# A change to a kernel

A Trainium2 kernel in raw Bass. Each change is traced through the code before it is run; then its result is given, and at the end why.

## The inputs

From the reference program:

~~~python
D_MODEL = 1024
BATCH = 1
SEQ = 512
DEPTH = 2
CHUNK = 64
N_MIXERS = 2
N_A = (DEPTH + 1) // 2
N_B = DEPTH // 2
D_RNN = D_MODEL
RG_BLOCKS = 4
RG_BW = D_RNN // RG_BLOCKS
CONV_W = 4
RG_C = 8.0
SB_HEADS = 16
SB_HEAD_DIM = D_MODEL // SB_HEADS
Q_BLOCK = 128
D_FF = int(math.ceil(8 * D_MODEL / 3 / 256) * 256)
RMS_EPS = 1e-6
DEPTH_2 = 1
GRID_W = 64
HEAD_DIM = 64
NA_HEADS = 8
NA_KH_MAX = 8
NA_KW = 16
NA_QBLK = 16
NA_BAND = 2 * NA_KW
NA_W = NA_HEADS * HEAD_DIM
GQA_HEADS = 8
GQA_KV_HEADS = 2
GQA_QBLK = 128
ROPE_THETA = 10000.0
GQA_Q_W = GQA_HEADS * HEAD_DIM
GQA_KV_W = GQA_KV_HEADS * HEAD_DIM
MEM_TOKENS = 256
MEM_HEADS = 4
MEM_HEAD_DIM = 128
MEM_W = MEM_HEADS * MEM_HEAD_DIM
N_BRANCH = 3
BRANCH_WIDTH = 512
GATE_W = N_BRANCH * D_MODEL
IN_W = 3 * NA_W + GQA_Q_W + 2 * GQA_KV_W + MEM_W + GATE_W
N_EXPERTS = 16
EC_CAPACITY_FACTOR = 2
D_FF_EXPERT = 1024
LN_EPS = 1e-5
DN_ALPHA = (2 * DEPTH_2) ** 0.25
DN_BETA = (8 * DEPTH_2) ** -0.25
NEG_INF = -1e30
def setup_inputs(seed=0):
    out = dict(first_inputs(seed))
    for name, value in second_inputs(seed + 1).items():
        if name != "x":
            out[name + "_2"] = value
    return out
def setup_inputs(seed=0):
    import zlib
    import numpy as np
    out = dict(_drawn_inputs(seed))
    spreads = {}
    factors = {'norm_mix_g': 2.92,
     'a_b_r': 8.0,
     'a_b_i': 8.0,
     'b_gate_2': 8.0,
     'na_rpb_2': 29.273,
     'gqa_q_gain_2': 8.0,
     'gqa_k_gain_2': 8.0,
     'ln2_b_2': 2.75}
    for name, (base, spread) in spreads.items():
        noise = np.random.default_rng([zlib.crc32(name.encode()), seed]).standard_normal(out[name].shape)
        drawn = base * np.exp(spread * noise) if base else spread * noise
        out[name] = __import__('jax').numpy.asarray(drawn.astype(out[name].dtype))
    for name, factor in factors.items():
        out[name] = (out[name] * factor).astype(out[name].dtype)
    return out
~~~

## The kernel

This version passes the check below. Parts that the changes do not touch are left out, as marked.

~~~python
import math
from collections import namedtuple
from contextlib import ExitStack
import numpy as np
import concourse.bass as bass
from concourse import mybir
F = mybir.dt.float32
R = mybir.dt.float32r
B16 = mybir.dt.bfloat16
ALU = mybir.AluOpType
ACT = mybir.ActivationFunctionType
AX = mybir.AxisListType
T = 512
D = 1024
DC = 8
FF = 2816
FH = 11
ALPHA = 2.0 ** 0.25
RMS_EPS = 1e-6
LN_EPS = 1e-5
NRAW = 6
NSPL = 3
AHEAD = 2
NE = 16
CAP = 64
NEARLY = 10
NRING = 15
NGATE = 4
NWARM = 21
VEC = {}
# ... lines 31 to 36 left out
NVEC = _at
CST = {}
# ... lines 39 to 43 left out
NCST = _at
NORMS = (("gmix", 0), ("gffn", 0), ("gmix", 8), ("gffn", 8), ("gfin", 0))
OFF = (0, 512, 1024, 896)
WID = (512, 384, 256, 128)
BAND = (0, 8, 24, 32)
class Signal:
    def __init__(self, sem, known, step=1):
        self.sem, self.known, self.step, self.n, self.at = sem, known, step, 0, {}
    def did(self, *event):
        self.n += self.step
        self.at[event] = self.n
        return self.sem, self.step
    def also(self, *event):
        self.at[event] = self.n
    def __call__(self, *event):
        return self.sem, self.known[event] if self.known is not None else 1
Group = namedtuple("Group", "units total n rhs fresh k0")
Part = namedtuple("Part", "u first tiles ends")
class Order:
    def __init__(self):
        self.steps, self.units, self.groups = [], [], {}
        self.bank, self.before = {}, {}
        self.free, self.freed = list(range(8)), {}
    def add(self, *step):
        self.steps.append(step)
    def claim(self, *key):
        b = self.free.pop(0)
        self.bank[key], self.before[key] = b, self.freed.get(b)
    def release(self, key, signal, *event):
        b = self.bank[key]
        assert b not in self.free
        self.freed[b] = (signal, event)
        self.free.append(b)
    def only(self, *which):
        self.free = list(which)
    def unit(self, name, idx, tiles):
        self.units.append((name, idx, tiles))
        return len(self.units) - 1
    def group(self, key, units, rhs, fresh=False, n=T, k0=0):
        parts = [u if isinstance(u, Part) else Part(self.unit(*u), 0, u[2], True) for u in units]
        self.groups[key] = Group(parts, sum(p.tiles for p in parts), n, rhs, fresh, k0)
        self.claim(*key)
    def tiles(self, key, k0, k1):
        g, k = self.groups[key], 0
        for p in g.units:
            a, b = max(k, k0), min(k + p.tiles, k1)
            if a < b:
                if a == k and p.first == 0:
                    self.add("split", p.u + AHEAD)
                self.add("mm", key, a, b)
            k += p.tiles
    def lin(self, key, units, rhs, fresh=False, n=T, k0=0):
        self.group(key, units, rhs, fresh, n, k0)
        self.tiles(key, 0, self.groups[key].total)
    def lin_steps(self, key, units, rhs, done, fresh=False, n=T, size=4):
        self.group(key, units, rhs, fresh, n)
        total = self.groups[key].total
        for k in range(0, total, size):
            self.tiles(key, k, min(k + size, total))
            if k + size >= total:
                done()
            yield
    def last(self, key):
        return "g", *key
def step(gen, n=1):
    for _ in range(n):
        if gen is not None:
            next(gen, None)
def finish(gen):
    for _ in gen:
        pass
def rglru_order(o):
    def x(c):
        o.lin(("x", c), [("win", (8 + c,), 8)], "h")
    def x_scaled(c):
        o.add("x_scaled", c)
        o.release(("x", c), "scaled", "x", c)
    def gates(n):
        u = len(o.units)
        o.units.append(("wri", (n,), 8))
        o.add("split", u + AHEAD)
        for p in range(2):
            for w in range(2):
                o.claim("ri", n, p, w)
        o.add("gates", n, u)
    def sigmoid(n, p, w):
        o.add("sigmoid", n, p, w)
        o.release(("ri", n, p, w), "gate", "ri", n, p, w)
    def sigmoids(n):
        for p in range(2):
            for w in range(2):
                sigmoid(n, p, w)
    def gt(c):
        o.lin(("gt", c), [("win", (c,), 8)], "h")
    def gelu_in(c):
        o.add("gelu_in", c // 2, c % 2)
        o.release(("gt", c), "scaled", "gt", c)
    def scan(n):
        o.add("gelu", n)
        o.add("scan", n)
    def out(c, last):
        key = ("out", 0, c, "last") if last else ("out", 0, c)
        add_x(o, key, c)
        if last or c > 3:
            o.add("high", 1, c)
            o.add("low", 1, c)
# ... lines 150 to 153 left out
    o.group(("x", 0), halves, "h", True)
    for c in range(DC):
        o.add("high", 0, c)
        o.add("low", 0, c)
        if c < 2:
            o.add("split", c)
    o.tiles(("x", 0), 0, 8)
    o.add("squares")
    x(1)
    rest(o, 0)
    x(2)
    o.add("lam", 0)
    x_scaled(0)
    x_scaled(1)
    o.add("taps", 0)
    o.add("lam", 1)
    x(3)
    o.add("x_high", 0)
    o.add("taps", 1)
    o.add("x_low", 0)
# ... lines 174 to 193 left out
    for n in range(1, 4):
# ... lines 195 to 203 left out
            o.add("x_high", c)
            x_scaled(c + 1)
            o.add("x_low", c)
            sigmoid(n, 0, 0)
            o.add("taps", c + 1)
            for p, w in ((0, 1), (1, 0), (1, 1)):
                sigmoid(n, p, w)
        else:
            gates(n)
            scan(n - 1)
            sigmoids(n)
            o.add("scan_out", n - 1)
        gt(2 * n)
        if n < 3:
            o.add("x_high", c + 1)
            o.add("x_low", c + 1)
        o.add("decay", n)
        o.add("decay_in", n, 0)
        gelu_in(2 * n)
        gt(2 * n + 1)
        o.add("decay_in", n, 1)
        o.add("decay_root", n)
        gelu_in(2 * n + 1)
    for c in range(4):
        o.lin(("out", 0, c), [("wout", (c, slice(None), slice(0, 6)), 6)], "y", fresh=c == 0)
        if c == 0:
            scan(3)
            o.add("scan_out", 3)
        out(c, False)
    u = o.unit("wout", (slice(0, 4), slice(None), slice(6, 8)), 8)
    for c in range(4):
        o.lin(("out", 0, c, "last"), [Part(u, 2 * c, 2, c == 3)], "y", fresh=c == 0, k0=6)
        out(c, True)
    for c in range(4, DC):
        o.lin(("out", 0, c), [("wout", (c,), 8)], "y")
        out(c, False)
def rest(o, n):
    o.claim("rs", n)
    o.add("rest", n)
    o.release(("rs", n), "root", "rs", n)
def add_x(o, key, c, mul=1.0):
    o.add("add_x", key, c, mul)
    o.release(key, "xup", *key)
# ... lines 247 to 269 left out
                def done(c=c, i=i):
                    if c == 0 and i == 0:
                        rest(o, 2)
                    o.add("qkv", c, i)
                    o.release(("qkv", c, i), "scaled", "qkv", c, i)
# ... lines 275 to 281 left out
            def done(c=c):
                add_x(o, ("out", 1, c), c)
# ... lines 284 to 290 left out
    def natural(c):
        o.claim("vn", c)
        o.add("vn", c)
        o.release(("vn", c), "turned", "vn", c)
    def values(c):
        o.claim("val", c)
        o.add("values", c)
        o.add("heads", c)
        o.release(("val", c), "lo", "o", c)
# ... lines 300 to 335 left out
def mixer2_order(o):
# ... lines 337 to 347 left out
    def claim_out(*key):
        b = 6 + oring[0] % 2
        oring[0] += 1
        o.bank[key], o.before[key] = b, obank[b]
    def release_out(key, signal, *event):
        obank[o.bank[key]] = (signal, event)
    def natural(key):
        o.claim(*key)
        o.add("natural", key)
        o.release(key, "turned", *key)
    def gate(g, d, size=4):
        def done():
            o.add("gate2", g, d)
            o.release(("gate", g, d), "scaled", "gate", g, d)
        gates.add((g, d))
        yield from o.lin_steps(("gate", g, d), [("w2", (22 + 8 * g + d,), 8)], "h", done, size=size)
    def branch(g, d, size=4):
        def done():
            o.add("branch", g, d)
            o.release(("br", g, d), "gated", "br", g, d)
        if (g, d) not in gates:
            yield from gate(g, d, size)
        yield from o.lin_steps(("br", g, d), [("wbr", (g, d), 4)], ("yp", g), done, fresh=d == 0, size=size)
    def branches(g, size=4):
        for d in range(DC):
            yield from branch(g, d, size)
    def mem_query(h):
        def done():
            if h == 0:
                rest(o, 4)
                o.add("final_x")
            started[0] = h
            o.add("qm", h)
            o.release(("qm", h), "scaled", "qm", h)
        yield from o.lin_steps(("qm", h), [("w2", (18 + h,), 8)], "h", done, fresh=h == 0)
    def staged(groups, work, counts, lag=2):
        units = [(g, u) for g in groups for u in range(g["n"])]
        then = None
        for i in range(len(units) + lag):
            if i < len(units):
                g, u = units[i]
                while u == 0 and not g["there"]():
                    step(work)
                g["score"](u, i % 3)
            step(work, counts[i % len(counts)])
            if then:
                then()
            then = None
            if i >= lag:
                g, u = units[i - lag]
                then = g["turn"](u, (i - lag) % 3)
        if then and lag == 1:
            step(work)
            then()
            then = None
        finish(work)
        if then:
            then()
    finish(mem_query(0))
    o.add("mem_halves")
    finish(mem_query(1))
    for h in range(4):
        o.lin(("mk", h), [("wmkv", (h,), 8)], "mem", fresh=h == 0, n=256)
        o.add("mk", h)
        o.release(("mk", h), "scaled", "mk", h)
        if h:
            natural(("mvn", h - 1))
        o.lin(("mv", h), [("wmkv", (4 + h,), 8)], "mem", n=256)
        o.add("mv", h)
        o.release(("mv", h), "scaled", "mv", h)
    natural(("mvn", 3))
    def mem_head(h):
        def score(u, k):
            key = ("ms", h, u)
            o.claim(*key)
            o.add("mem_score", h, u, k)
            o.release(key, "prob", *key)
        def turn(u, k):
            key = ("mt", h, u)
            o.claim(*key)
            o.add("mem_turn", h, u, k)
            o.release(key, "turn", *key)
            def values():
                claim_out("mo", h)
                o.add("mem_values", h)
                release_out(("mo", h), "lo", "b", 8 + h)
            return values if u == 3 else None
        return {"n": 4, "there": lambda: started[0] >= h, "score": score, "turn": turn}
    def rope(name, tile, size=4):
        def done():
            o.add("rope_a", name)
            o.release(("rope", name), "scaled", "rope", name)
        yield from o.lin_steps(("rope", name), [("w2", (tile,), 8)], "h", done, size=size)
        o.claim("rope_n", name)
        o.add("rope_b", name)
        o.release(("rope_n", name), "root", "rope", name)
        yield
        if size == 4:
            yield
        o.claim("rope_s", name)
        o.add("rope_c", name)
        o.release(("rope_s", name), "roped", "sin", name)
        there.add(name)
        yield
    def values_gq():
        def done():
            o.add("vg")
            o.release(("vg",), "scaled", "vg")
        yield from o.lin_steps(("vg",), [("w2", (17,), 8)], "h", done)
        natural(("vgn",))
    def mem_work():
        kg, vg = rope("k", 16), values_gq()
        step(kg, 1)
        yield
        step(kg, 1)
        yield
        step(kg, 1)
        step(vg, 1)
        yield
        step(vg, 1)
        yield
        yield from mem_query(2)
        q0 = rope("q0", 12)
        finish(kg)
        finish(vg)
        step(q0, 1)
        yield
        step(q0, 1)
        yield
        yield from mem_query(3)
        for i in range(NGATE):
            step(q0, 1)
            yield from gate(2, i)
        finish(q0)
    staged([mem_head(h) for h in range(4)], mem_work(), [1])
    def gqa_pair(c):
        def score(u, k):
            for y in range(2):
                o.claim("gs", c, u, y)
            o.add("gqa_score", c, u)
            for y in range(2):
                o.release(("gs", c, u, y), "prob", "gs", c, u, y)
        def turn(u, k):
            for y in range(2):
                o.claim("gt2", c, u, y)
            o.add("gqa_turn", c, u)
            for y in range(2):
                o.release(("gt2", c, u, y), "turn", "gt2", c, u, y)
            def values():
                if u == 0:
                    claim_out("go", c)
                o.add("gqa_values", c, u)
                if u == 3:
                    release_out(("go", c), "lo", "b", 4 + c)
            return values
        return {"n": 4, "there": lambda: f"q{c}" in there, "score": score, "turn": turn}
# ... lines 504 to 506 left out
                def done(name=name):
                    o.add(name, c)
                    o.release((name, c), "scaled", name, c)
# ... lines 510 to 517 left out
        def score(u, k):
            for y in range(2):
                o.claim("ns", c, u, y)
            o.add("na_score", c, u)
            for y in range(2):
                o.release(("ns", c, u, y), "masked", "ns", c, u, y)
# ... lines 524 to 531 left out
            def values():
                if u == 0:
                    claim_out("no", c)
                o.add("na_values", c, u)
                if u == 3:
                    release_out(("no", c), "lo", "b", c)
            return values
        return {"n": 4, "there": lambda: ("na", c) in there, "score": score, "turn": turn, "qkv": project}
    na_pairs = [na_pair(c) for c in range(4)]
    def gqa_work():
        br = branches(2, 2)
        for c in range(1, 4):
            q = rope(f"q{c}", 12 + c, 2)
            for w in "qqqqbbqbbbbqbb" if c == 1 else "qqqqbbqbbbbqbbbbbb":
                step(q if w == "q" else br)
                yield
        yield from br
        yield from na_pairs[0]["qkv"]()
    def na_work():
        br = branches(1, 2)
        for c in range(1, 4):
            q = na_pairs[c]["qkv"]()
            for w in "qqqqqqqqqqqqbbbbqqbbbbbbbb":
                step(q if w == "q" else br)
                yield
        yield from br
    staged([gqa_pair(c) for c in range(4)], gqa_work(), [4, 3], 1)
    o.add("na_bias", 1)
    for u in range(1, 4):
        o.add("na_mask", 0, u)
    o.add("na_bias", 2)
    staged(na_pairs, na_work(), [5], 1)
    for b in (6, 7):
        o.freed[b] = obank[b]
    o.only(*range(8))
    for d in range(DC):
        finish(branch(0, d))
        o.add("merged", d)
    for tb in range(4):
        for h in range(2):
            o.claim("mix", tb, h)
    o.add("residual")
    us = []
    for k in range(DC):
        us.append(o.unit("w2o", (slice(None), slice(None), k), 8))
        o.add("split", us[k] + AHEAD)
# ... lines 578 to 581 left out
    def block(tb, *between):
        for k in range(5, DC):
            o.add("mix", k, us[k], (tb,))
            for f, a in between:
                if a == k:
                    f()
        o.add("stat", 0, tb)
        o.add("norm", 0, tb)
        for h in range(2):
            o.release(("mix", tb, h), *(("lnx", "x", 0, tb), ("ln", "x", 0, tb))[h])
    def turned(tb):
        def run():
            for h in range(2):
                o.claim("xt", tb, h)
            o.add("x_turn", tb)
            o.release(("xt", tb, 0), "xnat", tb)
            o.release(("xt", tb, 1), "route", "xt", tb)
        return run
    def logits(tb):
        return lambda: o.add("logits", tb)
# ... lines 602 to 624 left out
    def gather(q, d):
        o.claim("ga", q, d)
        o.add("gather", q, d)
        o.release(("ga", q, d), "xs", q, d)
    def scatter(i, *tbs):
        for tb in tbs:
            for h in range(2):
                o.claim("sc", i, tb, h)
                o.add("scatter", i, tb, h)
                o.release(("sc", i, tb, h), "xup", "sc", i, tb, h)
    def carry(tb):
        for h in range(2):
            o.claim("fin", tb, h)
        o.add("carry", tb)
# ... lines 639 to 688 left out
    for tb in range(4):
# ... lines 690 to 693 left out
    def out_turned(tb):
        done = 2 * tb + 2
        for c in (2 * tb, 2 * tb + 1):
            o.claim("ot", c)
        for c in range(done):
            for b in range(tb + 1):
                if b == tb or c >= 2 * tb:
                    o.add("out_turn", c, b)
            if tb == 3:
                o.add("out", c)
    def normed(tb):
        o.add("norm", 1, tb)
        o.release(("fin", tb, 0), "lnx", "x", 1, tb)
        o.release(("fin", tb, 1), *(("lnx", "x", 1, tb, 1) if tb < 3 else ("ln", "x", 1, tb)))
        out_turned(tb)
    for tb in range(4):
# ... lines 710 to 713 left out
def whole_order():
    o = Order()
    rglru_order(o)
    ffn_order(o, 0, 2)
    sb_order(o)
    ffn_order(o, 1, 4)
    us = mixer2_order(o)
    o.n_dense = len(o.units)
    experts_order(o, us)
    return o
def program(nc, I, OUT, plan, stop=None):
    o = whole_order()
    S = {}
    with ExitStack() as ctx:
        def sb(name, shape, dt=F, cx=None):
            return (cx or ctx).enter_context(nc.sbuf_tensor(name, shape, dt))
        def signal(name, step=1):
            S[name] = Signal(ctx.enter_context(nc.semaphore("s_" + name)), plan[name] if plan is not None else None, step)
            return S[name]
        PS = ctx.enter_context(nc.psum_tensor("PS", [128, 8, 512], F))
        X = sb("X", [128, DC, T])
        V = sb("V", [128, NVEC])
        C = sb("C", [128, NCST])
        LC = sb("LC", [128, 16])
        WRT = sb("WRT", [128, DC, NE])
        AF = sb("AF", [128, 4 * NE])
        PO = sb("PO", [128, 4 * NE])
        SM = sb("SM", [128, 16])
        LB = sb("LB", [128, 16])
        dense = ExitStack()
        RS = sb("RS", [128, T], F, dense)
        ST = sb("ST", [128, T], F, dense)
        SQ = sb("SQ", [128, 2, T], F, dense)
        SA = sb("SA", [128, T], F, dense)
        HH = sb("HH", [128, DC, T], R, dense)
        HL = sb("HL", [128, DC, T], R, dense)
        RAW = [sb(f"RAW{i}", [128, 1024], F, dense) for i in range(NRAW)]
        WH = [sb(f"WH{i}", [128, 1024], R, dense) for i in range(NSPL)]
        WL = [sb(f"WL{i}", [128, 1024], R, dense) for i in range(NSPL)]
        GX = sb("GX", [128, 2, T], F, dense)
# ... lines 754 to 757 left out
        YH = sb("YH", [128, DC, T], R, ph)
        YL = sb("YL", [128, DC, T], R, ph)
        XB = [sb(f"XB{i}", [128, T + 4], F, ph) for i in range(2)]
        XC = [sb(f"XC{i}", [128, T], F, ph) for i in range(4)]
        XCH = [sb(f"XCH{i}", [128, T], R, ph) for i in range(4)]
        XCL = [sb(f"XCL{i}", [128, T], R, ph) for i in range(4)]
        GG = [sb(f"GG{i}", [128, T], F, ph) for i in range(2)]
        RI = [sb(f"RI{i}", [128, 2, T], F, ph) for i in range(2)]
        pa = ExitStack()
        ON = sb("ON", [128, 128], F, pa)
        WM = sb("WM", [128, T], R, pa)
        pa.close()
        TA = [sb(f"TA{i}", [128, 3, T], F, ph) for i in range(2)]
# ... lines 771 to 781 left out
        OH = sb("OH", [128, DC, T], R, ph)
        OL = sb("OL", [128, DC, T], R, ph)
        QK = [sb(f"QK{i}", [128, 3, T], F, ph) for i in range(2)]
        VN = [sb(f"VN{i}", [128, T], F, ph) for i in range(2)]
        ZP = [sb(f"ZP{i}", [128, 1280], F, ph) for i in range(2)]
        WT = [sb(f"WT{i}", [128, 1280], F, ph) for i in range(2)]
        IB = sb("IB", [128, 256], B16, ph)
        ph.close()
        ph = ExitStack()
        YP = [sb(f"YP{i}", [128, 2, 4, T], R, ph) for i in range(2)]
        ACC = sb("ACC", [128, DC, T], F, ph)
        HB = sb("HB", [128, 24], F, ph)
        pa = ExitStack()
        AT = sb("AT", [128, 4, T], F, pa)
        pm = ExitStack()
        MKV = sb("MKV", [128, 4, 2, 256], F, pm)
        QM = sb("QM", [128, 2, T], F, pm)
        pk = ExitStack()
        VT = sb("VT", [128, 2, 256], F, pk)
        pk.close()
        PM = [sb(f"PM{i}", [128, 256], F, pm) for i in range(3)]
        PT = [sb(f"PT{i}", [128, 2, T], F, pm) for i in range(2)]
        pm.close()
        pg = ExitStack()
        PG = [sb(f"PG{i}", [128, T], F, pg) for i in range(4)]
        GT2 = [sb(f"GT2{i}", [128, 4, 128], F, pg) for i in range(4)]
        pg.close()
        pn = ExitStack()
        BM = [None] * 4
        NV, BI = [None] * 2, [None] * 2
        for i in (1, 2, 3):
            BM[i] = sb(f"BM{i}", [128, 2, 256], F, pn)
        NV[1] = sb("NV1", [128, 1024], F, pn)
        BI[1] = sb("BI1", [128, 2, 384], F, pn)
        sb("gqa_end", [128, 768], F, pn)
        NB = sb("NB", [128, 4, 256], F, pn)
# ... lines 818 to 822 left out
        GH = sb("GH", [128, DC, T], R, ph)
        GL = sb("GL", [128, DC, T], R, ph)
# ... lines 825 to 828 left out
        XF = sb("XF", [128, 4, D], F, pa)
        pa.close()
        XL = sb("XL", [128, 4, D], R, px)
        early = [sb(f"SL{i}", [128, 2048], F, px) for i in range(3)]
        XH = sb("XH", [128, 4, D], R, px)
        pa = ExitStack()
        WK = sb("WK", [16, T], F, pa)
# ... lines 836 to 838 left out
        XS = sb("XS", [128, DC, 256], F, px)
        PE = sb("PE", [128, 4, 256], R, px)
        GT = [sb("GT0", [128, T], R, px), None]
# ... lines 842 to 844 left out
        HG = sb("HG", [128, D], F, px)
        HT = sb("HT", [128, DC, 128], F, px)
# ... lines 847 to 853 left out
        YOH = sb("YOH", [128, D], R, px)
        YOL = sb("YOL", [128, D], R, px)
        GT[1] = sb("GT1", [128, T], R, px)
        SL = early + late + once
        assert CST["bones"] + 2048 <= CST["iota"] and len(early) == NEARLY and len(SL) == NRING + 2
        BN = sb("BN", [128, 4, 2, 6], F, px)
        MV = sb("MV", [128, 4, 2], F, px)
        SD = sb("SD", [128, 3, 4], F, px)
        GA = sb("GA", [128, 8], F, px)
        T8 = sb("T8", [16, 8], F, px)
        IR = sb("IR", [128, 128], R, px)
        px.close()
        d_vec, d_cst, d_out = signal("d_vec", 16), signal("d_cst", 16), signal("d_out", 16)
        d_x = [signal(f"d_x{i}", 16) for i in range(DC)]
# ... lines 868 to 872 left out
        whs, hi, sq, root, gate, soft, prob, turn, silu, yout, xnat, lnx = (signal(n) for n in (
            "whs", "hi", "sq", "root", "gate", "soft", "prob", "turn", "silu", "yout", "xnat", "lnx"))
        wlo, summed, lo, rsv, scaled, conv, xup, turned, stick, smax, masked, gated, roped, route, xs, mul, ln = (
            signal(n) for n in ("wlo", "summed", "lo", "rsv", "scaled", "conv", "xup", "turned", "stick", "smax",
                                "masked", "gated", "roped", "route", "xs", "mul", "ln"))
        sa, pool, acc, xnl = (signal(n) for n in ("sa", "pool", "acc", "xnl"))
        def vec(n, i=0):
            return V[:, VEC[n] + i:VEC[n] + i + 1]
        def cst(n, a=0, w=128):
            return C[:, CST[n] + a:CST[n] + a + w]
        ident, ones, bones, anti = cst("ident"), cst("ones"), cst("bones"), cst("anti")
        MF = AT[:, :, :].rearrange("p a (b n) -> p (a b) n", n=256)
        MMH = YP[1][:, 0, :, :].rearrange("p a (b n) -> p (a b) n", n=256)
        MML = YP[1][:, 1, :, :].rearrange("p a (b n) -> p (a b) n", n=256)
        NQ = [AT[:, 2 - 2 * i:4 - 2 * i, :] for i in range(2)]
        KG, VG = AT[:, 0, :], AT[:, 1, :]
        ZG = [AT[:, 2, :], AT[:, 3, :]]
        ROPE = {"k": KG, "q0": ZG[0], "q1": ZG[1], "q2": ZG[0], "q3": ZG[1]}
        NT = [t[:, :].rearrange("p (j n) -> p j n", n=128) for t in (ST, SA)]
        units, nu = o.units, len(o.units)
        def rows(tb, h):
            return X[:, 4 * h:4 * h + 4, 128 * tb:128 * tb + 128]
        def bank(*key):
            return PS[:, o.bank[key], :]
        def by_row(t):
            return t.rearrange("p (r c i) -> p r c i", r=8, c=4)
        def by_column(t):
            return t.rearrange("p (c n) -> p c n", c=4)[:, :, ::-1].rearrange("p c (r i) -> p r c i", i=16)
        def window(cb, t):
            return t.rearrange("p (r w) -> p r w", r=8)[:, :, BAND[cb]:BAND[cb] + 32]
        def heads_bank(h):
            return PS[:, 3 * h:3 * h + 3, :].rearrange("p a b -> p (a b)")
        def freed(*key):
            name, event = o.before[key]
            return S[name](*event)
        def slot(i):
            if i in (NEARLY, NEARLY + 1):
                return NRING + i - NEARLY
            return (i if i < NEARLY else i - 2) % NRING
# ... lines 912 to 914 left out
                for e2 in range(2):
                    loads.append((I["wgu"][2 * i + e2, 128 * k:128 * k + 128, :], False))
            for k in range(4):
                for e2 in range(2):
                    loads.append((I["wdn"][2 * i + e2, 256 * k:256 * k + 256, :].rearrange("(a p) n -> p a n", p=128), True))
        def sp_program(e):
            e.dma_start(V[:, :], I["vec"]).then_inc(*d_vec.did())
            for u, (name, idx, nt) in enumerate(units):
                if u == 2:
                    e.wait_ge(*d_x[4]())
                if u >= NRAW:
                    e.wait_ge(*wlo("u", u - NRAW))
                src = I[name][idx]
                if name in ("wbo", "w2o") and len(idx) == 3 and isinstance(idx[2], int):
                    src = src.rearrange("c p n -> p c n")
                elif name == "wout" and isinstance(idx[0], slice):
                    src = src.rearrange("c p a n -> p c a n")
                dst = RAW[u % NRAW][:, 0:nt * 128]
                dst = (dst.rearrange("p (c a b) -> p c a b", c=4, a=2) if name == "wout" and isinstance(idx[0], slice)
# ... lines 934 to 952 left out
        def pool_program(e):
# ... lines 954 to 957 left out
            for kind, *a in o.steps:
# ... lines 959 to 972 left out
                elif kind == "m2_consts":
                    e.wait_ge(*xup("d", 1, 1, DC - 1))
                    e.dma_start(MF, I["mem"]).then_inc(*d_mem.did())
                elif kind == "na_bias":
# ... lines 977 to 988 left out
                elif kind == "na_mask":
# ... lines 990 to 995 left out
                    if cb == 0:
                        e.wait_ge(*gated("mask", 1))
                        e.wait_ge(*d_bias[c % 2](c, 1, 7))
                    m = cst("mask", 256 * (0, 1, 1, 2)[cb], 256).rearrange("p (a w) -> p a w", a=8)
# ... lines 1000 to 1009 left out
                elif kind == "branch" and a[0] == 1:
                    _, d = a
                    e.wait_ge(*gated("br", 1, d))
                    e.tensor_tensor(ACC[:, d, :], ACC[:, d, :], GX[:, d % 2, :], ALU.add).then_inc(*acc.did(1, d))
        def pool_norm(e, n, c):
            e.wait_ge(*sq(n, c))
            if c == 0:
                e.tensor_copy(SA[:, :], SQ[:, 0, :]).then_inc(*sa.did(n, 0))
            else:
                e.wait_ge(*sa(n, c - 1))
                e.tensor_tensor(SA[:, :], SA[:, :], SQ[:, c % 2, :], ALU.add).then_inc(*sa.did(n, c))
        def x_ready(e, n, c):
            if n == 0:
                e.wait_ge(*d_x[c]())
            else:
                e.wait_ge(*xup(*((None, ("out", 0, c) if c > 3 else ("out", 0, c, "last"), ("d", 0, 1, c), ("out", 1, c) if c % 2 else ("out", 1, c, "last"),
                                  ("d", 1, 1, c))[n])))
        def act_split(e, u):
            n = units[u][2] * 128
            e.wait_ge(*d_raw[u % NRAW](u))
            if u >= NSPL:
                e.wait_ge(*lin("u", u - NSPL))
            e.activation(WH[u % NSPL][:, 0:n], RAW[u % NRAW][:, 0:n], ACT.Copy).then_inc(*whs.did("u", u))
        def act_softmax(e, key, P, Sc, k, scale, free):
            if free is not None:
                e.wait_ge(*free)
            e.wait_ge(*smax("m", *key))
            e.activation(P, Sc, ACT.Exp, bias=SM[:, 4 * k + 1:4 * k + 2], scale=scale,
                         accum_out=SM[:, 4 * k + 2:4 * k + 3]).then_inc(*prob.did(*key))
        def act_turn(e, key, dst, n):
            e.wait_ge(*tr(*key))
            e.activation(dst, bank(*key)[:, 0:128 * n].rearrange("p (j q) -> p j q", j=n), ACT.Copy).then_inc(
                *turn.did(*key))
        def act_program(e):
            for c in range(DC):
                e.dma_start(X[:, c, :], I["x"][:, c, :]).then_inc(*d_x[c].did())
            for kind, *a in o.steps:
                if kind == "split":
# ... lines 1048 to 1050 left out
                elif kind == "high":
# ... lines 1052 to 1057 left out
                    if n:
                        if c >= 2:
                            e.wait_ge(*sa(n, c - 2))
                        e.activation(SQ[:, c % 2, :], X[:, c, :], ACT.Square).then_inc(*sq.did(n, c))
                elif kind == "squares":
                    e.dma_start(C[:, :], I["cst"]).then_inc(*d_cst.did("c"))
                    e.dma_start(WRT[:, :, :], I["wrt"]).then_inc(*d_cst.did())
                    for c in range(DC):
                        e.activation(S0[:, c, :], X[:, c, :], ACT.Square).then_inc(*sq.did(0, c))
                    e.activation(SM[:, 0:1], vec("eps", 0), ACT.Sqrt).then_inc(*gate.did("lam", 3))
                elif kind == "rest":
# ... lines 1069 to 1087 left out
                elif kind == "lam" and a[0] == 0:
                    lam = V[:, VEC["lam"]:VEC["lam"] + 8]
                    e.activation(LC[:, 8:16], lam, ACT.Abs).then_inc(*gate.did("lam", 0))
                    e.wait_ge(*gate("lam", 0))
                    e.activation(LC[:, 8:16], LC[:, 8:16], ACT.Exp, scale=-1.0).then_inc(*gate.did("lam", 1))
                    e.wait_ge(*gate("lam", 1))
                    e.activation(LC[:, 8:16], LC[:, 8:16], ACT.Ln, bias=1.0).then_inc(*gate.did("lam", 2))
                elif kind == "sigmoid":
                    n, p, w = a
# ... lines 1097 to 1101 left out
                elif kind == "decay":
                    n, = a
                    for p in range(2):
# ... lines 1105 to 1109 left out
                        e.wait_ge(*gate("ri", n, p, 0))
                        e.activation(TA[p][:, 0, :], RI[p][:, 0, :], ACT.Exp, scale=LC[:, c:c + 1]).then_inc(
                            *gate.did("a", n, p))
                        e.activation(TA[p][:, 1, :], RI[p][:, 0, :], ACT.Tanh, scale=LC[:, 8 + c:9 + c]).then_inc(
# ... lines 1114 to 1163 left out
                elif kind == "gate2":
                    g, d = a
                    G = ACC[:, d, :] if g == 2 else GX[:, d % 2, :]
# ... lines 1167 to 1282 left out
                elif kind == "halves":
# ... lines 1284 to 1286 left out
                    for h in range(2):
                        e.wait_ge(*xup("sc", 6, tb, h))
                        e.activation(XH[:, tb, 512 * h:512 * h + 512].rearrange("p (c t) -> p c t", c=4), rows(tb, h),
                                     ACT.Copy).then_inc(*hi.did("sum", tb, h))
# ... lines 1291 to 1295 left out
        def dve_split(e, u):
            n = units[u][2] * 128
            wh, wl, raw = WH[u % NSPL][:, 0:n], WL[u % NSPL][:, 0:n], RAW[u % NRAW][:, 0:n]
            e.wait_ge(*whs("u", u))
            e.tensor_tensor(wl, raw, wh.bitcast(F), ALU.subtract).then_inc(*wlo.did("u", u))
        def dve_low(e, dst, src, high, *event):
            e.wait_ge(*hi(*event))
            e.tensor_tensor(dst, src, high.bitcast(F), ALU.subtract).then_inc(*lo.did(*event))
        def dve_scaled(e, dst, src, done, event, m=1.0, r=None):
            r = RS[:, 0:T] if r is None else r
            e.wait_ge(*lin(*done))
            if m == 1.0:
                e.tensor_tensor(dst, src, r, ALU.mult).then_inc(*scaled.did(*event))
            else:
                e.scalar_tensor_tensor(out=dst, in0=src, scalar=m, in1=r, op0=ALU.mult, op1=ALU.mult).then_inc(
                    *scaled.did(*event))
        def dve_softmax_max(e, key, Sc, k, scale):
            m, nm = SM[:, 4 * k:4 * k + 1], SM[:, 4 * k + 1:4 * k + 2]
            if Sc is not None:
                e.wait_ge(*att(*key))
                e.tensor_reduce(m, Sc, AX.X, ALU.max).then_inc(*masked.did(*key))
            e.wait_ge(*masked(*key))
            e.tensor_scalar(nm, m, -scale, None, ALU.mult).then_inc(*smax.did("m", *key))
        def dve_softmax_div(e, key, P, k):
            su, ri = SM[:, 4 * k + 2:4 * k + 3], SM[:, 4 * k + 3:4 * k + 4]
            e.wait_ge(*prob(*key))
            e.reciprocal(ri, su).then_inc(*smax.did("r", *key))
            e.wait_ge(*smax("r", *key))
            e.tensor_scalar(P, P, ri, None, ALU.mult).then_inc(*smax.did("p", *key))
        def dve_program(e):
            for kind, *a in o.steps:
# ... lines 1327 to 1337 left out
                elif kind == "squares":
                    for c in range(1, DC):
                        e.wait_ge(*sq(0, c))
                        if c > 1:
                            e.wait_ge(*summed(c - 1))
                        e.tensor_tensor(SA[:, :], SA[:, :] if c > 1 else S0[:, 0, :], S0[:, c, :], ALU.add).then_inc(
                            *summed.did(c))
                elif kind == "rest":
                    n, = a
                    e.wait_ge(*root("rs", n))
                    e.reciprocal(RS[:, :], ST[:, :]).then_inc(*rsv.did(n))
                    e.wait_ge(*rsv(n))
                elif kind == "x_scaled":
# ... lines 1351 to 1367 left out
                elif kind == "lam" and a[0] == 1:
                    lam = V[:, VEC["lam"]:VEC["lam"] + 8]
                    e.tensor_scalar(LC[:, 0:8], lam, 0.0, 8.0, ALU.min, ALU.mult).then_inc(*conv.did("lam", 0))
                    e.wait_ge(*gate("lam", 2))
                    e.wait_ge(*conv("lam", 0))
                    e.scalar_tensor_tensor(out=LC[:, 0:8], in0=LC[:, 8:16], scalar=-8.0, in1=LC[:, 0:8], op0=ALU.mult,
                                           op1=ALU.add).then_inc(*conv.did("lam", 1))
                    e.wait_ge(*conv("lam", 1))
                    e.tensor_scalar(LC[:, 8:16], LC[:, 0:8], -1.0, None, ALU.mult).then_inc(*conv.did("lam"))
                elif kind == "gelu_in":
                    n, p = a
# ... lines 1379 to 1387 left out
                elif kind == "scan":
# ... lines 1389 to 1393 left out
                    for p in range(2):
                        t = TA[p][:, 1, :]
                        e.wait_ge(*conv("h", n, p))
                        e.wait_ge(*gate("gelu", n, p))
                        e.tensor_tensor(t, t, GG[p][:, :], ALU.mult).then_inc(*conv.did("y", n, p))
                elif kind == "scan_out":
# ... lines 1400 to 1402 left out
                elif kind == "add_x":
# ... lines 1404 to 1407 left out
                    if m == 1.0:
                        e.tensor_tensor(X[:, c, :], X[:, c, :], bank(*key), ALU.add).then_inc(*xup.did(*key))
                    else:
                        e.scalar_tensor_tensor(out=X[:, c, :], in0=bank(*key), scalar=m, in1=X[:, c, :], op0=ALU.mult,
                                               op1=ALU.add).then_inc(*xup.did(*key))
                elif kind == "swiglu":
                    l, half, f = a
# ... lines 1415 to 1447 left out
                elif kind == "m2_consts":
                    for n, (a0, w) in enumerate(((0, 512), (512, 256))):
# ... lines 1450 to 1452 left out
                        if n == 1:
                            e.tensor_copy(LB[:, :], bank("mask2")[:, 256:272]).then_inc(*gated.did("lb"))
                            e.tensor_tensor(WRT[:, :, :], WRT[:, :, :],
                                            V[:, VEC["l1g"]:VEC["l1g"] + DC].unsqueeze(2).to_broadcast([128, DC, NE]),
                                            ALU.mult).then_inc(*scaled.did("router"))
                        gated.also("mask", n)
                    e.tensor_scalar(HB[:, :], V[:, VEC["bg"]:VEC["bg"] + 24], 0.5, None, ALU.mult).then_inc(*gated.did("hb"))
                    e.tensor_scalar(LC[:, 0:8], V[:, VEC["gfin"]:VEC["gfin"] + 8], ALPHA, None, ALU.mult).then_inc(
                        *gated.did("gfin"))
                elif kind == "final_x":
                    e.wait_ge(*gated("gfin"))
                    for c in range(DC):
                        e.wait_ge(*sq(4, c))
                        e.scalar_tensor_tensor(out=X[:, c, :], in0=X[:, c, :], scalar=LC[:, c:c + 1], in1=RS[:, :],
                                               op0=ALU.mult, op1=ALU.mult).then_inc(*xup.did("final", c))
                elif kind == "qm":
                    h, = a
                    if h >= 2:
                        e.wait_ge(*att("ms", h - 2, 3))
                    dve_scaled(e, QM[:, h % 2, :], bank("qm", h), o.last(("qm", h)), ("qm", h))
                elif kind == "mem_halves":
                    for c in range(DC):
                        dve_low(e, MML[:, c, :], MF[:, c, :], MMH[:, c, :], "mem", c)
                elif kind == "mk":
# ... lines 1477 to 1495 left out
                elif kind == "gate2":
                    g, d = a
                    G = ACC[:, d, :] if g == 2 else GX[:, d % 2, :]
# ... lines 1499 to 1503 left out
                elif kind == "branch":
                    g, d = a
                    G = ACC[:, d, :] if g == 2 else GX[:, d % 2, :]
                    e.wait_ge(*gate("g", g, d))
                    e.wait_ge(*lin(*o.last(("br", g, d))))
                    e.scalar_tensor_tensor(out=G, in0=G, scalar=1.0, in1=bank("br", g, d), op0=ALU.add,
                                           op1=ALU.mult).then_inc(*gated.did("br", g, d))
                    if g == 0:
                        e.wait_ge(*gated("br", g, d))
                        e.wait_ge(*acc(1, d))
                        e.tensor_tensor(ACC[:, d, :], ACC[:, d, :], G, ALU.add).then_inc(*gated.did("acc", d))
                elif kind == "merged":
                    d, = a
# ... lines 1517 to 1543 left out
                elif kind == "rope_c":
                    name, = a
                    Z = ROPE[name]
# ... lines 1547 to 1552 left out
                elif kind == "gqa_score":
# ... lines 1554 to 1566 left out
                    for y in range(2):
                        P = PG[2 * (u % 2) + y][:, :]
# ... lines 1569 to 1582 left out
                elif kind == "nv":
# ... lines 1584 to 1587 left out
                    for cb in range(4):
                        e.tensor_tensor(NB[:, cb, :].rearrange("p (r w) -> p r w", r=8), window(cb, bank("nv", c)),
                                        window(cb, RS[:, :]), ALU.mult).then_inc(
                            *(scaled.did("nv", c) if cb == 3 else scaled.did("nv", c, cb)))
                elif kind == "na_score":
# ... lines 1593 to 1788 left out
        def pe_turn(e, key, parts):
            for j, src in enumerate(parts):
                m = e.transpose(bank(*key)[:, 128 * j:128 * j + 128], src, ident)
                if j == len(parts) - 1:
                    m.then_inc(*tr.did(*key))
        def pe_program(e):
            for kind, *a in o.steps:
# ... lines 1796 to 1925 left out
                elif kind == "rope_b":
                    name, = a
                    e.wait_ge(*freed("rope_n", name))
                    e.wait_ge(*sq("rope", name))
                    e.matmul(bank("rope_n", name), bones, SQ[:, 0, :], start=True, stop=True).then_inc(
                        *red.did("rope", name))
# ... lines 1932 to 1990 left out
                            m = e.matmul(bank("no", c)[p:p + 64, 128 * u:128 * u + 128], NV[c % 2][:, f:f + 64],
                                         NT[u % 2][:, 2 * y + j, :], start=j == 0, stop=j == 1, skip_group_check=True)
                    m.then_inc(*att.did("no", c, u))
                elif kind == "residual":
                    for tb in range(4):
                        for h in range(2):
                            if o.before["mix", tb, h]:
                                e.wait_ge(*freed("mix", tb, h))
                            for c in range(4):
                                e.matmul(bank("mix", tb, h)[:, 128 * c:128 * c + 128], rows(tb, h)[:, c, :], ident,
                                         start=c == 0, stop=False, is_transpose=True, skip_group_check=True)
                elif kind == "mix":
                    k, u, tbs = a
                    wh, wl = WH[u % NSPL], WL[u % NSPL]
                    if tbs[0] == 0:
                        e.wait_ge(*wlo("u", u))
                        e.wait_ge(*lo("g", k))
                    for tb in tbs:
                        xh, xl = (G[:, k, 128 * tb:128 * tb + 128] for G in (GH, GL))
# ... lines 2010 to 2094 left out
                elif kind == "scatter_t":
                    q, j = a
                    e.wait_ge(*freed("gt", "e", q, j))
                    pe_turn(e, ("gt", "e", q, j), [PE[:, tb, 128 * j:128 * j + 128].bitcast(F) for tb in range(4)])
                elif kind == "h_turn":
# ... lines 2100 to 2121 left out
                elif kind == "scatter":
                    i, tb, h = a
                    if tb == 0:
                        e.wait_ge(*lo("y2", i, h))
                        e.wait_ge(*turn("gt", i // 2, i % 2))
                    if i < 7:
                        out = bank("sc", i, tb, h)
# ... lines 2129 to 2137 left out
                    e.matmul(out, hot, YOH[:, cols], start=0 < i < 7, stop=False, skip_group_check=True)
                    e.matmul(out, hot, YOL[:, cols], start=False, stop=True, skip_group_check=True).then_inc(
                        *ex.did("sc", i, tb, h))
                elif kind == "carry":
# ... lines 2142 to 2164 left out
def _consts():
    c = np.zeros((128, NCST), np.float32)
    i = np.arange(128)
    def put(n, a):
        c[:, CST[n]:CST[n] + a.shape[1]] = a
# ... lines 2170 to 2193 left out
    put("iota", np.tile(np.arange(1, 65, dtype=np.float32), (128, 1)))
    return c
def _tiles(w):
    k, n = w.shape
    return np.ascontiguousarray(w.reshape(k // 128, 128, n // 128, 128).transpose(2, 1, 0, 3))
# ... lines 2199 to 2202 left out
    def put(n, v):
        vec[:, VEC[n]:VEC[n] + v.shape[1]] = v
# ... lines 2205 to 2239 left out
        "win": _tiles(f["a_w_in"][0]),
# ... lines 2241 to 2256 left out
def _build(nc, arrays, plan, stop=None):
    aps = {n: nc.dram_tensor(f"in_{n}_dram", a.shape, mybir.dt.from_np(a.dtype), kind="ExternalInput").ap()
           for n, a in arrays.items()}
    out = nc.dram_tensor("out_dram", (DC, 128, T), F, kind="ExternalOutput").ap()
    return program(nc, aps, out, plan, stop)
def kernel(**inputs):
    import concourse.bacc as _bacc
    from concourse.bass_utils import run_bass_kernel_spmd as _run
    arrays = _layout(inputs)
    plan = _build(_bacc.Bacc("TRN2", target_bir_lowering=False, num_devices=1), arrays, None)
    nc = _bacc.Bacc("TRN2", target_bir_lowering=False, num_devices=1)
    _build(nc, arrays, plan)
    r = _run(nc, [{f"in_{n}_dram": a for n, a in arrays.items()}], core_ids=[0])
    got = r.results[0]["out_dram"]
    return np.ascontiguousarray(got.reshape(D, T).T)[None]
~~~

## The check

Each version is built for the chip and then run in the instruction-level simulator with its race detector on. The run must end, and the outputs must be finite and agree with the reference within bounds. A version can fail by a data race, a semaphore race, a deadlock, NaN or inf, wrong values, a read of memory that it has not written, or a refusal by the build. The simulator fills memory that was never written with NaN and refuses most reads of bytes that still belong to an earlier tile.

## Change 1, to the kernel above

~~~diff
--- before.py
+++ after.py
@@ -160,8 +160,10 @@
     o.tiles(("x", 0), 0, 8)
     o.add("squares")
     x(1)
+    o.group(("x", 2), [("win", (10,), 8)], "h")
+    o.tiles(("x", 2), 0, 3)
     rest(o, 0)
-    x(2)
+    o.tiles(("x", 2), 3, 8)
     o.add("lam", 0)
     x_scaled(0)
     x_scaled(1)
@@ -210,11 +212,13 @@
                 sigmoid(n, p, w)
         else:
             gates(n)
-            scan(n - 1)
+            o.add("gelu", n - 1)
+            gt(2 * n)
+            o.add("scan", n - 1)
             sigmoids(n)
             o.add("scan_out", n - 1)
-        gt(2 * n)
         if n < 3:
+            gt(2 * n)
             o.add("x_high", c + 1)
             o.add("x_low", c + 1)
         o.add("decay", n)
@@ -227,7 +231,10 @@
     for c in range(4):
         o.lin(("out", 0, c), [("wout", (c, slice(None), slice(0, 6)), 6)], "y", fresh=c == 0)
         if c == 0:
-            scan(3)
+            o.add("gelu", 3)
+        elif c == 1:
+            o.add("scan", 3)
+        elif c == 2:
             o.add("scan_out", 3)
         out(c, False)
     u = o.unit("wout", (slice(0, 4), slice(None), slice(6, 8)), 8)
@@ -375,14 +382,12 @@
         def done():
             if h == 0:
                 rest(o, 4)
-                o.add("final_x")
             started[0] = h
             o.add("qm", h)
             o.release(("qm", h), "scaled", "qm", h)
         yield from o.lin_steps(("qm", h), [("w2", (18 + h,), 8)], "h", done, fresh=h == 0)
-    def staged(groups, work, counts, lag=2):
+    def staged(groups, work, counts, lag=2, then=None, defer=False):
         units = [(g, u) for g in groups for u in range(g["n"])]
-        then = None
         for i in range(len(units) + lag):
             if i < len(units):
                 g, u = units[i]
@@ -401,8 +406,9 @@
             then()
             then = None
         finish(work)
-        if then:
+        if then and not defer:
             then()
+        return then
     finish(mem_query(0))
     o.add("mem_halves")
     finish(mem_query(1))
@@ -479,7 +485,7 @@
             step(q0, 1)
             yield from gate(2, i)
         finish(q0)
-    staged([mem_head(h) for h in range(4)], mem_work(), [1])
+    last_values = staged([mem_head(h) for h in range(4)], mem_work(), [1], defer=True)
     def gqa_pair(c):
         def score(u, k):
             for y in range(2):
@@ -542,7 +548,7 @@
         br = branches(2, 2)
         for c in range(1, 4):
             q = rope(f"q{c}", 12 + c, 2)
-            for w in "qqqqbbqbbbbqbb" if c == 1 else "qqqqbbqbbbbqbbbbbb":
+            for w in "qqqqbbqbbbqb" if c == 1 else "qqqqbbqbbbbqbb":
                 step(q if w == "q" else br)
                 yield
         yield from br
@@ -555,7 +561,9 @@
                 step(q if w == "q" else br)
                 yield
         yield from br
-    staged([gqa_pair(c) for c in range(4)], gqa_work(), [4, 3], 1)
+        for d in range(2):
+            yield from gate(0, d, 2)
+    staged([gqa_pair(c) for c in range(4)], gqa_work(), [4, 3], 1, last_values)
     o.add("na_bias", 1)
     for u in range(1, 4):
         o.add("na_mask", 0, u)
@@ -565,6 +573,7 @@
         o.freed[b] = obank[b]
     o.only(*range(8))
     for d in range(DC):
+        o.add("final_x", d)
         finish(branch(0, d))
         o.add("merged", d)
     for tb in range(4):
@@ -803,8 +812,8 @@
         PT = [sb(f"PT{i}", [128, 2, T], F, pm) for i in range(2)]
         pm.close()
         pg = ExitStack()
+        GT2 = [sb(f"GT2{i}", [128, 4, 128], F, pg) for i in range(4)]
         PG = [sb(f"PG{i}", [128, T], F, pg) for i in range(4)]
-        GT2 = [sb(f"GT2{i}", [128, 4, 128], F, pg) for i in range(4)]
         pg.close()
         pn = ExitStack()
         BM = [None] * 4
@@ -921,7 +930,7 @@
             e.dma_start(V[:, :], I["vec"]).then_inc(*d_vec.did())
             for u, (name, idx, nt) in enumerate(units):
                 if u == 2:
-                    e.wait_ge(*d_x[4]())
+                    e.wait_ge(*d_x[2]())
                 if u >= NRAW:
                     e.wait_ge(*wlo("u", u - NRAW))
                 src = I[name][idx]
@@ -1460,11 +1469,11 @@
                     e.tensor_scalar(LC[:, 0:8], V[:, VEC["gfin"]:VEC["gfin"] + 8], ALPHA, None, ALU.mult).then_inc(
                         *gated.did("gfin"))
                 elif kind == "final_x":
-                    e.wait_ge(*gated("gfin"))
-                    for c in range(DC):
-                        e.wait_ge(*sq(4, c))
-                        e.scalar_tensor_tensor(out=X[:, c, :], in0=X[:, c, :], scalar=LC[:, c:c + 1], in1=RS[:, :],
-                                               op0=ALU.mult, op1=ALU.mult).then_inc(*xup.did("final", c))
+                    c, = a
+                    if c == 0:
+                        e.wait_ge(*gated("gfin"))
+                    e.scalar_tensor_tensor(out=X[:, c, :], in0=X[:, c, :], scalar=LC[:, c:c + 1], in1=RS[:, :],
+                                           op0=ALU.mult, op1=ALU.mult).then_inc(*xup.did("final", c))
                 elif kind == "qm":
                     h, = a
                     if h >= 2:
@@ -1997,6 +2006,8 @@
                             if o.before["mix", tb, h]:
                                 e.wait_ge(*freed("mix", tb, h))
                             for c in range(4):
+                                if tb == 0:
+                                    e.wait_ge(*xup("final", 4 * h + c))
                                 e.matmul(bank("mix", tb, h)[:, 128 * c:128 * c + 128], rows(tb, h)[:, c, :], ident,
                                          start=c == 0, stop=False, is_transpose=True, skip_group_check=True)
                 elif kind == "mix":
~~~

### Trace

1. The hunks, in order.
   - rglru start: group ("x",2) is claimed and runs tiles 0-3 before `rest(o, 0)`, and tiles 3-8 after it.
   - n=3 branch: gelu(2), gt(6), scan(2), then sigmoids; gt stays in place for n<3.
   - out loop: gelu, scan and scan_out of 3 move to c = 0, 1, 2.
   - `final_x` leaves `mem_query` and becomes one step per d before `finish(branch(0, d))`.
   - `staged` gains `then` and `defer`; the mem stage hands its last values() to the GQA stage.
   - gqa_work strings are shorter; na_work appends gate(0,0) and gate(0,1).
   - GT2 and PG swap places in SBUF.
   - SP waits for d_x[2] instead of d_x[4].
   - The DVE `final_x` drops the sq(4,c) waits.
   - PE `residual` gains xup("final",·) waits.

2. Split of x(2). Does the second `o.tiles` call add a second weight split? The test is `a == k and p.first == 0`. Call one has k=0, a=0 and adds split u+2. Call two has k=0, a=3 and adds none. The units are 0 and 1 (halves of x0), 2 (x1) and 3 (x2), so split 5 moves before `rest`. On ACT it waits lin("u",2), which is x(1), already ahead of it on PE. PE reaches the rs matmul after three tiles whose operands need nothing from `rest`. Banks: x0, x1, x2 and rs are four claims out of eight. pe_tiles is left out, but its interface already takes partial ranges, as in `lin_steps`. No cycle.

3. n=3 order. Does gt(6) find a bank? gates(3) claims 4; gt(4) and gt(5) were released by `gelu_in`; the n=2 steps end the x groups with `x_scaled(c + 1)`. That makes 4+1 claims of 8. Its split is two units past it and waits lin of the gates(3) unit, whose PE step precedes gt(6). gates(3) needs banks freed by the n=2 `x_scaled` and sigmoid steps, which are earlier. GG: gelu(2) and scan(2) use it, and gelu_in(6) comes only after scan(2), so DVE order and the existing waits see the same sequence for each buffer. Some of those lines are left out, but no pair touching GG or TA changes order.

4. Out loop. Is y(6..7) read before scan_out(3)? The first four groups take `slice(0, 6)`, so y 0..5. scan_out(3) falls at c=2, and the "last" groups with `k0=6` follow c=3. out(0..2) add only to X and use their own banks. Closed.

5. Deferred mem values. By hand: the mem stage has 16 units with lag 2; its last trip sets then = values of head 3, and `defer` returns it. GQA stage, i=0: score(0,0), four work steps "qqqq", then `then()`. claim_out was called for mo 0..2 with banks 6, 7, 6; mo 3 gets 7, and go 0 gets 6 later at i=2. The order of claims is as the ring expects. Branch(2,·) reads b 8..11, and its first 'b' step comes at i=1, after `mem_values` is listed. So no wait points forward.

6. Does the later mem_values(3) meet reused SBUF? Offsets in floats from the pm base:
   - MKV 0-2048, QM 2048-3072, PM 3072-3840, PT0 3840-4864, PT1 4864-5888.
   - New layout: GT2 0-2048, PG 2048-4096.
   - mem_values(3) needs head 3 of MKV, 1536-2048, and PT1. PT1 is past PG's end at 4096.
   - Before mem_values in the order, only score(0,0) writes PG[0..1], 2048-3072, which is QM. Its last readers are mem_score matmuls, ahead of the gs matmuls on PE, and ACT's exponential waits on smax, which depends on gs. The Trainium skill's TensorE page says matmuls start and complete in program order, so those reads are finished.
   - PG[2..3], 3072-4096, cover PM and the front of PT0: read by mem_turn and mem_values(2), before gs(0,1) on PE.
   - GT2[2..3], 1024-2048, cover MKV head 3. They are written for u=1 through `act_turn`, which waits tr; those transposes follow mem_values(3) on PE. Ordered.

7. gqa strings. c=1 holds six q and six b; c=2,3 hold six q and eight b. A size-2 rope takes four lin steps, one for rope_b and one for rope_c, so six is enough to set `there`. Does q2 now overwrite ZG[0] before pair 0 has finished? Cumulative steps: 4, 7, 11, 14, 18. q2 starts at step 13 (i=3), and rope_a is reached at step 16 (i=4), after gqa_score(0,3) was listed at i=3. q3's rope_a is step 30, at i=8, after gqa_score(1,3) at i=7. So any wait on those scores points backwards. Remaining b steps run in `yield from br`.

8. gate(0,0) and gate(0,1) early. G is GX[:, d%2]. Previous users are branch(1,6) and branch(1,7), read by Pool into acc(1,d). The sequence per GX slot stays branch(1,6), gate(0,0), branch(0,0), gate(0,2), and likewise for slot 1. The waits before the gate2 write are in left-out lines; only two gates are ahead, one for each slot, so no slot has two owners. `gates.add` makes branch(0,0) skip its own gate. Their banks are released in done(), before `o.only(*range(8))`.

9. final_x inputs. Is RS still r4 at the late point? `nv` multiplies by RS in the NA phase and gate(0,7) still needs it, so it lives through that loop. LC[:,0:8] is written with gfin in m2_consts; no printed line after that writes LC. DVE wrote RS and waited rsv itself.

10. Removed sq(4,c) waits. Can DVE overwrite X[c] while ACT squares it? `pool_norm` waits sq(n,c) for each c, then chains sa; RS comes from that sum through root("rs",4), and DVE's reciprocal waits root. DVE therefore passes every sq(4,c) already. The high copy of X is covered by DVE's own wait on hi in its `low` step. The PE side of `rest` is left out, but it is the only route from SA to RS.

11. Readers of the scaled X. Residual transposes are the next printed reader. For tb=0, h=0 and 1, c=0..3 the waits are xup("final",0..7), all eight, before any tb=1 read; a tb=0 transpose of chunk 4h+c follows its own wait. xup is incremented by DVE only, so values rise in order. All final steps precede `residual` in the order, hence no deadlock.

12. SP wait. d_x[c] has its own semaphore with one DMA each; d_x[2] just starts unit 2 earlier. `x_ready` still waits for each X chunk.

13. Forecast. The riskiest new access is GT2/PG over MKV and QM while mem_values(3) is pending; PE program order plus the tr and smax waits close it. The unseen GX waits remain a small doubt. A pass is expected.

Verdict before the run: it passes the check (chance of passing: 85 in 100).

### Result

The version passed the check.

## Why change 1 passed

A near version failed with a data race:

~~~text
RaceCondition: Single-core race (core 0)
READ(X) without proper synchronization with prior op WRITE(X) which is DVE instruction #1253, but this READ is only synchronized with DVE instructions through #1249.
Prior Instruction I-6053 : DVE TensorScalarPtr out=[dt.float32@X_set+3584:[[4096, 128], [1, 512]]] in=[dt.float32@X_set+3584:[[4096, 128], [1, 512]], dt.float32@LC_set+7:[[16, 128], [1, 1]], dt.float32@RS_set:[[512, 128], [1, 512]]] op0=AluOpType.mult reverse0=False op1=AluOpType.mult reverse1=False apply_transpose=False is_tensor_scalar_addr=False is_scalar_tensor_tensor=True is_tensor_tensor_scan=False negate_second_output=False  update:S[s_xup]++1
[cut]
~~~

From that version to this one:

~~~diff
--- before.py
+++ after.py
@@ -2007,4 +2007,6 @@
                                 e.wait_ge(*freed("mix", tb, h))
                             for c in range(4):
+                                if tb == 0:
+                                    e.wait_ge(*xup("final", 4 * h + c))
                                 e.matmul(bank("mix", tb, h)[:, 128 * c:128 * c + 128], rows(tb, h)[:, c, :], ident,
                                          start=c == 0, stop=False, is_transpose=True, skip_group_check=True)
~~~

The place most easily broken was the read of X by `residual` on PE. Before change 1, all of `final_x` ran when `mem_query(0)` finished, so PE's many later waits on DVE results covered it. Change 1 puts `o.add("final_x", d)` just before `branch(0, d)`, so chunk 7 is rescaled near the end of the merge, while `residual` otherwise waits only on `freed("mix", tb, h)`, which concerns banks and not X.

The added `e.wait_ge(*xup("final", 4 * h + c))` covers chunks 0 to 7 in the tb = 0 pass, ahead of the transposes for later tb. The near version lacks exactly those two lines. Its message names the DVE write at X+3584, which is 7 × 512, with scalar LC+7: `final_x` for chunk 7. The reader had synchronised only through DVE #1249, and the write is #1253. The reader itself is cut; likely it is the transpose of chunk 7 at h = 1, c = 3.

The deciding rule comes from the message and the code: a cross-engine read of what a compute instruction wrote needs a wait that covers the write, such as one on the writer's own increment, on that of a later compute instruction of that engine, or on an increment of an engine that had itself waited for one of these.

The trace in hindsight. The forecast was right. Step 11 decided it: eight waits, 4h + c from 0 to 7, all met in the tb = 0 pass before later reads. The layout sums of step 6 (5888 and 4096) and the step counts of step 7 (13, 16, 30) recount. Some steps rest partly on left-out lines: 2 (the two halves, `pe_tiles`), 3 (GG and TA order), 6 (which PT and GT2 index each step uses), 7 (`rope_a`'s waits), 8 (waits before `gate2` writes GX) and 10 (PE's part of `rest`). The pass settles these for the simulator's check; on a chip they are not run.

To carry over. When an in-place rescale of a buffer is moved from early in a kernel to just before its readers, check that the first reader on another engine has a wait that covers that rescale for each chunk, such as one on its own increment or on that of a later compute instruction of its engine, since a wait for a free PSUM bank need not cover the operand.
